# A change to a kernel

A Trainium2 kernel in raw Bass. Each change is traced through the code before it is run; then its result is given, and at the end why.

## The inputs

From the reference program:

~~~python
D_MODEL = 1024
BATCH = 1
SEQ = 1024
DEPTH = 1
DEC_BATCH = 8
DEC_SEQ = 4
PAST_LEN = 4096
PAGE_SIZE = 128
C_CONV = D_MODEL
CONV_WIDTH = 31
N_HEADS = 8
QK_NOPE = 128
QK_ROPE = 64
V_DIM = 128
Q_LORA = 384
KV_LORA = 256
ROPE_THETA = 10000.0
Q_BLOCK = 128
ATTN_SCALE = (QK_NOPE + QK_ROPE) ** -0.5
D_FF = 2816
FFN_CONV_WIDTH = 3
DN_ALPHA = (2.0 * DEPTH) ** 0.25
DN_BETA = (8.0 * DEPTH) ** -0.25
LN_EPS = 1e-5
RMS_EPS = 1e-6
SPLIT_Q = 2 * C_CONV
SPLIT_KV = SPLIT_Q + Q_LORA
SPLIT_KR = SPLIT_KV + KV_LORA
SPLIT_GATE = SPLIT_KR + QK_ROPE
IN_WIDTH = SPLIT_GATE + 2 * D_MODEL
POOL_NUM, POOL_DEN = 5, 4
kernel_name = 'hybrid_conformer_mla_convffn_deepnorm_step'
~~~

The reference program's inputs, by name, type and shape:

~~~text
x_prompt: float32 [1, 1024, 1024]
x_sample: float32 [8, 4, 1024]
cache_kv_latent: float32 [1, 320, 128, 256]
cache_k_rope: float32 [1, 320, 128, 64]
state_conv: float32 [1, 8, 30, 1024]
state_ffn_conv: float32 [1, 8, 2, 5632]
page_table: int32 [8, 32]
w_in: float32 [1, 1024, 4800]
b_in: float32 [1, 4800]
conv_dw_w: float32 [1, 31, 1024]
conv_dw_b: float32 [1, 1024]
conv_ln_g: float32 [1, 1024]
conv_ln_b: float32 [1, 1024]
w_conv_out: float32 [1, 1024, 1024]
q_norm_g: float32 [1, 384]
w_uq: float32 [1, 384, 1536]
kv_norm_g: float32 [1, 256]
w_uk: float32 [1, 256, 8, 128]
w_uv: float32 [1, 256, 8, 128]
w_mla_out: float32 [1, 1024, 1024]
w_mix_out: float32 [1, 1024, 1024]
ln1_g: float32 [1, 1024]
ln1_b: float32 [1, 1024]
w_up: float32 [1, 1024, 5632]
ffn_dw_w: float32 [1, 3, 5632]
ffn_dw_b: float32 [1, 5632]
w_down: float32 [1, 2816, 1024]
ln2_g: float32 [1, 1024]
ln2_b: float32 [1, 1024]
~~~

## The kernel

This version passes the check below. Parts that the changes do not touch are left out, as marked.

~~~python
from contextlib import ExitStack
import numpy as np
import concourse.bass as bass
from concourse import mybir
F32 = mybir.dt.float32
F32R = mybir.dt.float32r
BF16 = mybir.dt.bfloat16
I32 = mybir.dt.int32
ALU = mybir.AluOpType
ACT = mybir.ActivationFunctionType
AX = mybir.AxisListType
P = 128
D = 1024
S = 1024
NB, NT = 8, 4
NS = NB * NT
T = S + NS
CW = 31
FW = 3
H = 8
DN, DR, DV = 128, 64, 128
QL, KL = 384, 256
PAST, PAGE = 4096, 128
NPAGES = PAST // PAGE
F = 2816
SCALE = (DN + DR) ** -0.5
ALPHA = 2.0 ** 0.25
LN_EPS, RMS_EPS = 1e-5, 1e-6
C_Q = 2 * D
C_KV = C_Q + QL
C_KR = C_KV + KL
C_G = C_KR + DR
NEG = -1.0e30
MT = D // P
CH = T // 3
KT = D // P
FT = F // P
HALO = CW - 1
KEEP = HALO + NS
V_A, V_GL, V_Q, V_KV, V_KR = 0, 8, 16, 19, 21
V_GA, V_GB, V_CB, V_LG, V_LB, V_QG, V_KG, V_FB = 22, 30, 38, 46, 54, 62, 65, 67
V_L1G = V_FB + 2 * FT
V_L1B = V_L1G + MT
V_ROWS = V_L1B + MT
def program(nc, A, O):
    ctx = ExitStack()
    with ctx:
        base0 = (nc.sbuf_base + 63) // 64 * 64
        top = nc.sbuf_usable_end
        def at(name, shape, dt, off):
            size = int(np.prod(shape[1:])) * (2 if dt == BF16 else 4)
            assert base0 + off + size <= top, (name, base0 + off + size, top)
            return nc.alloc_sbuf_tensor_at(name, shape, dt, offset=base0 + off)
        def sem(name):
            return ctx.enter_context(nc.semaphore(name))
        ident = at("ident", [P, P], F32, 0)
        maskc = at("maskc", [P, P], F32, 512)
        ones = at("ones", [P, P], F32, 1024)
# ... lines 59 to 64 left out
        RAW, HL = 2, 4
# ... lines 66 to 76 left out
        XB = MT * T * 4
# ... lines 78 to 82 left out
        Y = R1 + 3 * XB
        GB = 4352
# ... lines 85 to 90 left out
        Z = R1 + 4 * XB
# ... lines 92 to 101 left out
        psx = [ctx.enter_context(nc.psum_tensor(f"ps{n}", [P, 3, 512], F32)) for n in "ab"]
        pst = ctx.enter_context(nc.psum_tensor("pst", [P, 2, 512], F32))
        def acc(j):
            return psx[j % 2][:, :, 0:CH]
        def dram(name, shape):
            return nc.dram_tensor(name, shape, F32, kind="Internal").ap()
        xt_d = dram("xt_d", [MT, P, T])
        ga_d = dram("ga_d", [MT, P, T])
        gb_d = dram("gb_d", [MT, P, T])
        z_d = dram("z_d", [6, P, T])
        ma_d = dram("ma_d", [MT, P, T])
        X0 = R1
        zbuf = at("zbuf", [P, 6, T], F32, X0)
        qnl = at("qnl", [P, 3, T], F32R, X0 + 3 * 4224)
        gab = [at(f"gab{j}", [P, T], F32, X0 + 25344 + j * 4224) for j in range(2)]
        sqb = at("sqb", [P, 5, T], F32, X0 + 33792)
        ckvh = at("ckvh", [P, 2, T], F32R, X0 + 33792)
        ckvl = at("ckvl", [P, 2, T], F32R, X0 + 42240)
        kr2 = at("kr2", [P, T], F32R, X0 + 50688)
        krl = at("krl", [P, T], F32R, X0 + 54912)
        cs = at("cs", [P, T], F32, X0 + 59136)
        rk = at("rk", [P, T], F32, X0 + 63360)
        qnh = at("qnh", [P, 3, T], F32R, Z)
        rq = at("rq", [P, T], F32, Z + 12672)
        qrt2 = at("qrt2", [P, T], F32, X0 + 54912)
        U0 = X0 + 2 * XB
        orow = [at(f"orow{j}", [P, KL + DR], F32, X0 + 25344 + j * 1280) for j in range(2)]
        qh = at("qh", [P, T], F32R, X0)
        ql = at("ql", [P, T], F32R, X0 + 4224)
        qr2 = at("qr2", [P, T], F32R, X0 + 8448)
        qrt = at("qrt", [P, T], F32, X0 + 8448)
        qrf = at("qrf", [P, T], F32, X0 + 63360)
        vt = at("vt", [P, H, T], F32, U0)
        pth = at("pth", [P, 8, 2 * P], F32R, U0 + 33792)
        ptl = at("ptl", [P, 8, 2 * P], F32R, U0 + 41984)
        knh = at("knh", [P, S], F32R, U0 + 50176)
        knl = at("knl", [P, S], F32R, U0 + 54272)
        vh = at("vh", [P, 8, P], F32R, U0 + 58368)
        vl = at("vl", [P, 8, P], F32R, U0 + 62464)
        pbuf = [at(f"pbuf{j}", [P, S], F32, (Z + 16896, Z + 20992, Z + 12672)[j]) for j in range(3)]
        qsn = at("qsn", [P, H, NS], F32, Z + 25088)
        qsr = at("qsr", [P, H, NS], F32, Z + 26112)
        cnr = at("cnr", [NS, KL], F32, Z + 27136)
        mnew = at("mnew", [H * NT, NB, NS], F32, Z + 28160)
        cnT = at("cnT", [P, 2, NS], F32, Z + 29184)
        krT = at("krT", [DR, NS], F32, Z + 29440)
        idx = at("idx", [P, NB, 4], I32, Z + 29568)
        ptb = at("ptb", [P, NB], I32, Z + 29728)
# ... lines 150 to 153 left out
        HT = H * NT
        NTL = PAST // P
        cb = [at(f"cb{j}", [P, NTL, KL], F32, X0 + j * 32768) for j in range(2)]
        A0 = U0 + XB
        rk2 = [at(f"rk{j}", [P, 512], F32R, A0 + j * 2048) for j in range(2)]
# ... lines 159 to 162 left out
        qall = at("qall", [P, 3, NB, HT], F32, A0 + 55552)
        orw = at("orw", [HT, KL], F32, Z + 29888)
        qcf = [at(f"qcf{j}", [P, 3, HT], F32, Z + 30912 + j * 384) for j in range(2)]
        mxc = [at(f"mxc{j}", [HT, 9], F32, Z + 31680 + j * 64) for j in range(2)]
# ... lines 167 to 192 left out
        FK = (FW - 1) * (1 + NB)
# ... lines 194 to 237 left out
        ga_in = [sem(f"gate_a_in{j}") for j in range(2)]
        ma_out = [sem(f"merged_a_out{j}") for j in range(2)]
        z_in = sem("z_reloaded")
        rms_sq = sem("rms_squared")
        rms_n = sem("rms_scaled")
        rms_h = sem("rms_hi_done")
        rms_l = sem("rms_lo_done")
        rms_c = sem("rms_chain")
        orow_t = sem("latent_rows_transposed")
        orow_r = sem("latent_rows_read")
        orow_out = [sem(f"latent_rows_out{j}") for j in range(2)]
        hq_in = sem("head_weights_in")
        proj_done = sem("q_projected")
# ... lines 251 to 334 left out
        def take(name, j):
            ring[name] = (j, uses[j])
            uses[j] += 1
# ... lines 338 to 353 left out
        NG = FT // 2
        PAIRS = (NG - 1) // 2
        assert NG % 2 == 1
        def kinds(g):
            return (GATE0, VAL0, GATE1, VAL1) if g == "first" else (DOWN0, DOWN1) if g == "last" else range(6)
        def blk(g, kind):
            if g in ("first", "last"):
                n = (N5 if g == "first" else N5 + 4 + 6 * (NG - 1)) + list(kinds(g)).index(kind)
                return n, n
            n = N5 + 4 + kind + 6 * g[1]
            return 12 * g[0] + n, n
        def acc5(g, kind, q, mm=0):
            if g == "first":
                return U5[q] + (kind == GATE1 or kind == VAL1)
            if g == "last":
                return U5[q] + 2 + 6 * (NG - 1) + (2 if kind == DOWN1 else 0) + mm // 2
            k = {GATE0: 0, VAL0: 0, DOWN0: 1, GATE1: 3, VAL1: 3, DOWN1: 4}[kind] + mm // 2
            return 12 * g[0] + (U5[q] + 2 + 6 * g[1] + k)
        def inner(g, kind):
            t = 1 if kind in (GATE1, VAL1) else 0
            return (t if g == "first" else 4 * g[0] + (2 + 2 * g[1] + t)), t
        w_in_v = A["w_in"].rearrange("l (k p) c -> p (l k) c", p=P)
        w_co_v = A["w_conv_out"].rearrange("l (k p) c -> p (l k) c", p=P)
        def slot3(t, n):
            return t[:, n % t.shape[1], :].rearrange("p (k c) -> p k c", c=P)
        def split(x):
            return x.rearrange("p (c n) -> p c n", n=CH)
        gate_cols = (0, D, C_G + D, C_G)
        kr_parts = ((0, 64, 0), (64, 32, 32), (96, 32, 0))
        def place(j, g):
            return (j + g + (g >= 2)) % 2
        W = psx[1][:, 2, :]
        block = ctx.enter_context(nc.Block())
        @block.sync
        def _(sp):
            for t in range(4):
                sp.dma_start(xrow[t][:, :], A["x_prompt"][0, t * P:(t + 1) * P, :]).then_inc(x_in[t], 16)
                if t == 0:
                    sp.dma_start(ident[:, :], A["c_ident"]).then_inc(c_in, 16)
            for t in range(4, 9):
                sp.wait_ge(x_hi, t - 3)
# ... lines 395 to 399 left out
            def load(n, src):
                sp.wait_ge(lo_done, n + 1)
                sp.dma_start(slot3(wraw, n % RAW), src).then_inc(raw_in[n % RAW], 16)
# ... lines 403 to 446 left out
            HQ = DN + DR
# ... lines 448 to 459 left out
            def w_next(n):
                if n < N4:
                    load(n, w_mla_v[:, :, (n - N3) * P:(n - N3 + 1) * P])
                elif n < N5:
                    load(n, w_mix_v[:, :, (n - N4) * P:(n - N4 + 1) * P])
                else:
                    c = ((n - N5) // 2) * P + ((n - N5) % 2) * F
                    load(n, w_up_v[:, :, c:c + P])
            def merge_in(m):
                sp.dma_start(tmp[m % 2][:, :], gb_d[m]).then_inc(gm_in[m % 2], 16)
                sp.dma_start(stg[m % 2][:, :], ma_d[m]).then_inc(gm_in[m % 2], 16)
            w_next(N3)
            w_next(N3 + 1)
            sp.wait_ge(vs_done, 1)
            sp.wait_ge(ma_out[0], 16 * (MT // 2 + 1))
            sp.wait_ge(ma_out[1], 16 * (MT // 2 + 1))
            for j in range(2):
                sp.wait_ge(stg_out[j], 16 * (MT + 4))
# ... lines 478 to 525 left out
            sp.wait_ge(krow_out, 16 * (NB + 1))
            sp.wait_ge(orow_out[0], 32 * 5)
            sp.wait_ge(orow_out[1], 32 * 4)
            sp.wait_ge(ffn_out, 16 * (1 + NB))
            for j in range(4):
                sp.wait_ge(y_out[j], 16 * (3 if j else 4))
        @block.scalar
        def _(act):
            def hi(n):
                act.wait_ge(raw_in[n % RAW], 16 * (n // RAW + 1))
                act.wait_ge(w_used, n + 1)
                nc.scalar.activation(whi[:, n % HL, :], wraw[:, n % RAW, :], ACT.Copy).then_inc(hi_done, 1)
            for j in range(2):
                act.sem_inc(stg_out[j], 16)
                act.sem_inc(ma_out[j], 16)
            for t in range(9):
                n = P if t < 8 else NS
# ... lines 543 to 558 left out
            nc.scalar.activation(maskb[:, :], maskc[:, :], ACT.Copy)
            nc.scalar.activation(identb[:, :], ident[:, :], ACT.Copy)
            act.wait_ge(tr_read, 5)
            with act.Fori(0, MT // 2) as i:
# ... lines 563 to 591 left out
            def read_z(name, k, j, v):
                hi(N1B + k + 2)
                q, n = ring[name]
                act.wait_ge(w_used, N1B + k + HL + 1)
                act.wait_ge(stg_out[j], 16 * (MT + k // 2 + 1))
                nc.scalar.activation(split(stg[j][:, :]), acc(q), ACT.Identity, bias=vec[:, v:v + 1]
                                     ).then_inc(free[q], 1)
                act.wait_ge(free[q], n + 2)
                act.dma_start(z_d[k], stg[j][:, :]).then_inc(stg_out[j], 16)
            def squares(ms):
                for m in ms:
                    act.wait_ge(ln_c, m + 1)
                    if m >= 2:
                        act.wait_ge(ln_s2, m)
                    nc.scalar.activation(tmp[m % 2][:, :], u[:, m, :], ACT.Square).then_inc(ln_sq, 1)
            def stat_read(name, k, dst, scale, eps=None):
                q, n = ring[name]
                act.wait_ge(stat_done, k)
                if eps is None:
                    nc.scalar.activation(split(dst), acc(q), ACT.Copy, scale=scale).then_inc(free[q], 1)
                else:
                    nc.scalar.activation(split(dst), acc(q), ACT.Sqrt, scale=scale, bias=eps).then_inc(free[q], 1)
# ... lines 614 to 643 left out
            for j in range(2):
                act.wait_ge(stg_out[j], 16 * (MT + 4))
            act.dma_start(zbuf[:, :, :], z_d.rearrange("k p n -> p k n")).then_inc(z_in, 16)
            for j in range(2):
                act.dma_start(gab[j][:, :], ga_d[j]).then_inc(ga_in[j], 16)
            act.dma_start(cs[:, :], A["c_rope"]).then_inc(cs_in, 16)
            act.wait_ge(z_in, 16)
            for k in range(5):
                nc.scalar.activation(sqb[:, k, :], zbuf[:, k if k < 2 else k + 1, :], ACT.Square).then_inc(rms_sq, 1)
            def after_ya(m):
                if m + 2 < MT:
                    hi(N1C + m + 2)
                q, n = ring[f"ya{m}"]
                act.wait_ge(free[q], n + 2)
                act.dma_start(ma_d[m], stg[m % 2][:, :]).then_inc(ma_out[m % 2], 16)
                if m + 2 < MT:
                    act.dma_start(gab[m % 2][:, :], ga_d[m + 2]).then_inc(ga_in[m % 2], 16)
            def hi_head(h, s):
                act.wait_ge(raw_in[0], 16 * h + 16 * (N2 // RAW + 1))
                act.wait_ge(hq_in, 64 * h + 64)
                act.wait_ge(w_used, 2 * h + (N2 + 1))
                nc.scalar.activation(whi[:, (N2 + 2 * s) % HL, :], wraw[:, 0, :], ACT.Copy).then_inc(hi_done, 1)
            def hi_head_v(h, s):
                act.wait_ge(raw_in[1], 16 * h + 16 * (N2 // RAW + 1))
                act.wait_ge(w_used, 2 * h + (N2 + 2))
                nc.scalar.activation(whi[:, (N2 + 1 + 2 * s) % HL, 0:2 * P], wraw[:, 1, 0:2 * P], ACT.Copy
                                     ).then_inc(hi_done, 1)
            after_ya(0)
            after_ya(1)
            stat_read("skv", 3, rk[:, :], 1.0 / KL, RMS_EPS)
            stat_read("sq", 4, rq[:, :], 1.0 / QL, RMS_EPS)
            after_ya(2)
            after_ya(3)
            act.wait_ge(cs_in, 16)
            for k in range(2):
                act.wait_ge(rms_n, k + 1)
                nc.scalar.activation(ckvh[:, k, :], zbuf[:, k, :], ACT.Copy).then_inc(rms_h, 1)
            after_ya(4)
            act.wait_ge(rms_n, 3)
            nc.scalar.activation(kr2[0:DR, :], zbuf[0:DR, 2, :], ACT.Copy).then_inc(rms_h, 1)
            nc.scalar.activation(kr2[DR:P, :], zbuf[0:DR, 2, :], ACT.Copy).then_inc(rms_h, 1)
            after_ya(5)
            for k in range(3):
                act.wait_ge(rms_n, k + 4)
                nc.scalar.activation(qnh[:, k, :], zbuf[:, k + 3, :], ACT.Copy).then_inc(rms_h, 1)
            after_ya(6)
            hi_head(0, 0)
            hi_head_v(0, 0)
            after_ya(7)
            act.dma_start(mnew[:, :, :], A["c_new"]).then_inc(smp_in, 16)
            act.dma_start(part[:, :], A["c_part"]).then_inc(smp_in, 16)
            act.dma_start(ptb[:, :], A["page_table"]).then_inc(smp_in, 16)
            act.wait_ge(ma_out[0], 16 * 5)
            act.wait_ge(ma_out[1], 16 * 5)
            for t in range(9):
                n = P if t < 8 else NS
                j = t % 2
                act.wait_ge(orow_t, t + 1)
                if t >= 2:
                    act.wait_ge(orow_out[j], 32 * (t // 2))
                if t == 8:
                    nc.scalar.activation(cnr[:, :], pst[0:n, j, 0:KL], ACT.Copy)
                nc.scalar.activation(orow[j][0:n, :], pst[0:n, j, 0:KL + DR], ACT.Copy).then_inc(orow_r, 1)
                act.wait_ge(orow_r, t + 1)
                if t < 8:
                    dc, dk = O["ckv_p"][0, 0, t * P:(t + 1) * P, :], O["kr_p"][0, 0, t * P:(t + 1) * P, :]
                else:
                    dc, dk = (O[x][0].rearrange("b t c -> (b t) c") for x in ("ckv_s", "kr_s"))
                act.dma_start(dc, orow[j][0:n, 0:KL]).then_inc(orow_out[j], 16)
                act.dma_start(dk, orow[j][0:n, KL:]).then_inc(orow_out[j], 16)
            nc.scalar.activation(cnT[:, :, :], zbuf[:, 0:2, S:], ACT.Copy)
            nc.scalar.activation(krT[:, :], zbuf[0:DR, 2, S:], ACT.Copy).then_inc(orow_r, 1)
            def cum(i):
                return i if i < 4 else 4 + 2 * (i - 4)
            def act_project(h, s):
                act.wait_ge(orow_r, 10)
                act.wait_ge(proj_done, 2 * h + 1)
                nc.scalar.activation(split(qh[:, :]), acc(0), ACT.Copy, scale=SCALE).then_inc(proj_hi, 1)
                act.wait_ge(qr_t, 3 * h + 3)
                nc.scalar.activation(qr2[0:DR, :], qrf[0:DR, :], ACT.Copy).then_inc(proj_hi, 1)
                act.wait_ge(w_used, 2 * h + (N2 + HL + 1))
                nc.scalar.activation(knh[:, :].rearrange("p (b n) -> p b n", b=2), psx[0][:, 0:2, :], ACT.Copy
                                     ).then_inc(proj_hi, 1)
            def act_values(h, s):
                act.wait_ge(w_used, 2 * h + (N2 + HL + 2))
                nc.scalar.activation(vh[:, :, :].rearrange("p (b k) n -> p b (k n)", b=2), psx[1][:, 0:2, :], ACT.Copy
                                     ).then_inc(proj_hi, 1)
            def act_head(h, s, more):
                for i in range(11):
                    if i < 8:
                        act.wait_ge(mx_done, 8 * h + (i + 1))
# ... lines 735 to 777 left out
            def evac_hi(b, j, g, first):
                act.wait_ge(ct_done, 8 * b + (g + 1))
                if g >= 2 or not first:
                    act.wait_ge(sc_done, 8 * b + (g - 1))
                nc.scalar.activation(rk2[g % 2][0:DR, :], psx[0][0:DR, 2, :], ACT.Copy).then_inc(kr_h, 1)
                nc.scalar.activation(cth[g % 2], psx[place(j, g)][:, 0:2, :], ACT.Copy).then_inc(ct_h, 1)
            def copy_scores(b, j, g):
                act.wait_ge(sc_done, 8 * b + (g + 1))
                nc.scalar.activation(sc[j][:, g * 512:(g + 1) * 512], pst[0:HT, g % 2, :], ACT.Copy).then_inc(sc_c, 1)
            def act_exp(b, j):
                act.wait_ge(mf_done, 2 * b + 2)
                act.wait_ge(sc_c, 8 * b + 8)
                nc.scalar.activation(sc[j][:, :], sc[j][:, :], ACT.Exp, bias=nms[:, j:j + 1], accum_out=rsu[:, j:j + 1]
                                     ).then_inc(ex_done, 1)
            def prob_read(b, x):
                act.wait_ge(spt_done, b + 1)
                nc.scalar.activation(px[:, :, :].rearrange("p t q -> p (t q)").rearrange("p (b n) -> p b n", b=2),
                                     psx[x][:, 0:2, :], ACT.Copy).then_inc(spt_e, 1)
            def act_sample(b, j, first=False):
                for g in range(8):
                    evac_hi(b, j, g, first)
                    if g == 1:
                        if not first:
                            act_exp(b - 1, 1 - j)
                        copy_scores(b, j, 0)
                        if not first:
                            prob_read(b - 1, (j + 2) % 2)
                    elif g > 1:
                        copy_scores(b, j, g - 1)
                copy_scores(b, j, 7)
# ... lines 808 to 912 left out
        def _(pool):
# ... lines 914 to 919 left out
            def lo(n):
                pool.wait_ge(hi_done, n + 1)
                nc.gpsimd.tensor_tensor(wlo[:, n % HL, :], wraw[:, n % RAW, :], whi[:, n % HL, :].bitcast(F32),
                                        ALU.subtract).then_inc(lo_done, 1)
# ... lines 924 to 941 left out
            def gather(b, g):
                pool.indirect_dma_start(kb[:, 8 * g:8 * g + 8, :].rearrange("p t c -> p (t c)"), None, kr_rows,
                                        bass.IndirectOffsetOnAxis(ap=idx[:, b, g:g + 1], axis=0)).then_inc(k_in[g], 16)
                if b >= 2:
                    pool.wait_ge(spv_done, 6 * (b - 2) + (2, 3, 4, 6)[g])
                pool.indirect_dma_start(cb[b % 2][:, 8 * g:8 * g + 8, :].rearrange("p t c -> p (t c)"), None, kv_rows,
                                        bass.IndirectOffsetOnAxis(ap=idx[:, b, g:g + 1], axis=0)
                                        ).then_inc(c_in_q[b % 2][g], 16)
            pool.wait_ge(idx_done, 4)
            pool.wait_ge(s_done, 8 * H)
            pool.wait_ge(pv_done, 4 * H + 1)
            pool.wait_ge(orow_out[0], 32 * 5)
            pool.wait_ge(orow_out[1], 32 * 4)
            for g in range(4):
                gather(0, g)
# ... lines 957 to 965 left out
            def pool_ffn(g):
                for kind in kinds(g):
                    n, ns = blk(g, kind)
                    pool.wait_ge(hi_done, n + 3)
                    nc.gpsimd.tensor_tensor(wlo[:, (ns + 2) % HL, :], wraw[:, (ns + 2) % RAW, :],
                                            whi[:, (ns + 2) % HL, :].bitcast(F32), ALU.subtract).then_inc(lo_done, 1)
# ... lines 972 to 981 left out
        def _(dve):
# ... lines 983 to 1003 left out
            STEPS = 5 + 2 * CW
# ... lines 1005 to 1008 left out
                    def link(ins):
                        ins.then_inc(conv_chain, 1)
                        at_[0] += 1
                        return at_[0]
                    def after(k):
                        dve.wait_ge(conv_chain, STEPS * m + k)
# ... lines 1015 to 1047 left out
            def ready(name):
                q, n = ring[name]
                dve.wait_ge(free[q], n + 2)
# ... lines 1051 to 1070 left out
            def merge_a(m):
                q, n = ring[f"ya{m}"]
                dve.wait_ge(w_used, N1C + m + HL + 1)
                dve.wait_ge(ga_in[m % 2], 16 * (m // 2 + 1))
                dve.wait_ge(ma_out[m % 2], 16 * (m // 2 + 1))
                nc.vector.tensor_tensor(split(stg[m % 2][:, :]), acc(q), split(gab[m % 2][:, :]), ALU.mult
                                        ).then_inc(free[q], 1)
# ... lines 1078 to 1086 left out
            for k in range(2):
                nc.vector.scalar_tensor_tensor(out=zbuf[:, k, :], in0=zbuf[:, k, :], scalar=vec[:, V_KG + k:V_KG + k + 1],
                                               in1=rk[:, :], op0=ALU.mult, op1=ALU.mult).then_inc(rms_n, 1)
            dve.wait_ge(cs_in, 16)
            nc.vector.tensor_tensor(qrt2[0:DR, :], zbuf[DR:P, 2, :], cs[DR:P, :], ALU.mult)
            nc.vector.tensor_tensor(zbuf[0:DR, 2, :], zbuf[0:DR, 2, :], cs[0:DR, :], ALU.mult).then_inc(rms_c, 1)
            dve.wait_ge(rms_c, 3)
            nc.vector.tensor_tensor(zbuf[0:DR, 2, :], zbuf[0:DR, 2, :], qrt2[0:DR, :], ALU.add).then_inc(rms_n, 1)
            for k in range(2):
                dve.wait_ge(rms_h, k + 1)
                nc.vector.tensor_tensor(ckvl[:, k, :], zbuf[:, k, :], ckvh[:, k, :].bitcast(F32), ALU.subtract
                                        ).then_inc(rms_l, 1)
            merge_a(4)
            for k in range(3):
                nc.vector.scalar_tensor_tensor(out=zbuf[:, k + 3, :], in0=zbuf[:, k + 3, :],
                                               scalar=vec[:, V_QG + k:V_QG + k + 1], in1=rq[:, :], op0=ALU.mult,
                                               op1=ALU.mult).then_inc(rms_n, 1)
            merge_a(5)
            dve.wait_ge(rms_h, 4)
            nc.vector.tensor_tensor(krl[0:DR, :], zbuf[0:DR, 2, :], kr2[0:DR, :].bitcast(F32), ALU.subtract
                                    ).then_inc(rms_l, 1)
            merge_a(6)
            for k in range(3):
                dve.wait_ge(rms_h, k + 5)
                nc.vector.tensor_tensor(qnl[:, k, :], zbuf[:, k + 3, :], qnh[:, k, :].bitcast(F32), ALU.subtract
                                        ).then_inc(rms_l, 1)
            merge_a(7)
            def cum(i):
                return i if i < 4 else 4 + 2 * (i - 4)
            def dve_project(h, s):
                dve.wait_ge(proj_hi, 4 * h + 1)
                nc.vector.tensor_scalar(qsn[:, bass.ds(h, 1), :].rearrange("p o n -> p (o n)"), psx[0][:, 2, CH - NS:CH],
                                        SCALE, None, ALU.mult)
                nc.vector.scalar_tensor_tensor(out=split(ql[:, :]), in0=acc(0), scalar=SCALE,
                                               in1=split(qh[:, :].bitcast(F32)), op0=ALU.mult, op1=ALU.subtract
                                               ).then_inc(free[0], 1)
                dve.wait_ge(proj_done, 2 * h + 2)
                nc.vector.scalar_tensor_tensor(out=split(qrf[0:DR, :]), in0=psx[1][0:DR, :, 0:CH], scalar=SCALE,
                                               in1=split(cs[0:DR, :]), op0=ALU.mult, op1=ALU.mult).then_inc(qr_t, 1)
                nc.vector.scalar_tensor_tensor(out=split(qrt[0:DR, :]), in0=psx[1][DR:P, :, 0:CH], scalar=SCALE,
                                               in1=split(cs[DR:P, :]), op0=ALU.mult, op1=ALU.mult).then_inc(free[1], 1)
                dve.wait_ge(free[1], 6 * h + (U2[1] + 2))
                nc.vector.tensor_tensor(qrf[0:DR, :], qrf[0:DR, :], qrt[0:DR, :], ALU.add).then_inc(qr_t, 1)
                dve.wait_ge(qr_t, 3 * h + 2)
                for r in (0, DR):
                    last = nc.vector.tensor_copy(qsr[r:r + DR, bass.ds(h, 1), :].rearrange("p o n -> p (o n)"),
                                                 qrf[0:DR, S:])
                last.then_inc(qr_t, 1)
                dve.wait_ge(proj_hi, 4 * h + 2)
                nc.vector.tensor_tensor(qr2[DR:P, :], qrf[0:DR, :], qr2[0:DR, :].bitcast(F32), ALU.subtract
                                        ).then_inc(qr_lo, 1)
                dve.wait_ge(proj_hi, 4 * h + 3)
                nc.vector.tensor_tensor(knl[:, :].rearrange("p (b n) -> p b n", b=2), psx[0][:, 0:2, :],
                                        knh[:, :].bitcast(F32).rearrange("p (b n) -> p b n", b=2), ALU.subtract
                                        ).then_inc(free[0], 1)
            def dve_values(h, s):
                dve.wait_ge(proj_hi, 4 * h + 4)
                nc.vector.tensor_tensor(vl[:, :, :].rearrange("p (b k) n -> p b (k n)", b=2), psx[1][:, 0:2, :],
                                        vh[:, :, :].bitcast(F32).rearrange("p (b k) n -> p b (k n)", b=2),
                                        ALU.subtract).then_inc(free[1], 1)
# ... lines 1147 to 1155 left out
                                                ALU.mult).then_inc(p_done, 1)
                    if i < 8:
                        dve.wait_ge(s_done, 8 * h + (i + 1))
                        src = psx[i % 2][:, :, :].rearrange("p b n -> p (b n)")[:, 0:(i + 1) * P]
                        nc.vector.reduce_max(nmx[:, i:i + 1], src, axis=AX.X, negate=True).then_inc(mx_done, 1)
                        if i == 0:
                            dve_values(h, s)
                    if i >= 2:
                        q = i - 2
                        for g in range(cum(q + 1) - cum(q)):
                            nb = min(4, q + 1 - 4 * g)
                            dve.wait_ge(pt_hi, 12 * h + (cum(q) + g + 1))
                            cols = slice((q % 2) * P, (q % 2 + 1) * P)
                            nc.vector.tensor_tensor(ptl[:, 4 * g:4 * g + nb, cols],
                                                    pst[:, (cum(q) + g) % 2, 0:nb * P].rearrange("p (k n) -> p k n", n=P),
                                                    pth[:, 4 * g:4 * g + nb, cols].bitcast(F32), ALU.subtract
                                                    ).then_inc(pt_lo, 1)
                if more:
                    dve_project(h + 1, 1 - s)
            dve.sem_inc(pt_lo, 2)
            dve.wait_ge(orow_r, 10)
            dve_project(0, 0)
            dve.wait_ge(smp_in, 16 * 3)
            for g in range(4):
                nc.vector.tensor_scalar(idx[:, :, g], ptb[:, :], 16.0, part[:, g:g + 1],
                                        ALU.mult, ALU.add).then_inc(idx_done, 1)
            with dve.Fori(0, H // 2 - 1) as i:
                for s in range(2):
                    dve_head(2 * i + s, s, True)
            dve_head(H - 2, 0, True)
            dve_head(H - 1, 1, False)
            dve.wait_ge(pv_done, 4 * H + 1)
            hbt = lambda x: x.rearrange("p (h b t) -> p b h t", h=H, b=NB)
            nc.vector.tensor_copy(qall[:, 2, :, :].rearrange("p b (h t) -> p b h t", h=H),
                                  hbt(qsr[:, :, :].rearrange("p h n -> p (h n)"))).then_inc(ql_c, 1)
            for j in range(2):
                nc.vector.tensor_scalar(qc[j][:, :, HT:], ident[:, HT:].unsqueeze(1).to_broadcast([P, 6, P - HT]), 0.0,
                                        None, ALU.mult).then_inc(qc_done, 1)
            dve.wait_ge(ql_p, 1)
            for k in range(2):
                nc.vector.tensor_copy(qall[:, k, :, :].rearrange("p b (h t) -> p b h t", h=H),
                                      hbt(psx[0][:, 0, k * H * NS:(k + 1) * H * NS])).then_inc(ql_c, 1)
            def queries(b, j):
                src = qall[:, :, bass.ds(b, 1), :].rearrange("p k o n -> p k (o n)")
                nc.vector.tensor_copy(qc[j][:, 0:3, 0:HT], src).then_inc(qc_done, 1)
                dve.wait_ge(qc_done, 3 * b + 3)
                nc.vector.tensor_tensor(qc[j][:, 3:6, 0:HT], src, qc[j][:, 0:3, 0:HT].bitcast(F32), ALU.subtract
                                        ).then_inc(qc_done, 1)
                nc.vector.tensor_copy(qcf[j][:, :, :], src).then_inc(qc_done, 1)
            def out_read(b):
                return nc.vector.tensor_copy(ol[:, :, bass.ds(b, 1), :].rearrange("p k o n -> p k (o n)"),
                                             W[:, 320:320 + 2 * HT].rearrange("p (k n) -> p k n", k=2))
            def evac_lo(j, b, g):
                dve.wait_ge(kr_h, 8 * b + (g + 1))
                nc.vector.tensor_tensor(rk2[g % 2][DR:P, :], psx[0][0:DR, 2, :], rk2[g % 2][0:DR, :].bitcast(F32),
                                        ALU.subtract).then_inc(kr_l, 1)
                dve.wait_ge(ct_h, 8 * b + (g + 1))
                nc.vector.tensor_tensor(ctl[g % 2], psx[place(j, g)][:, 0:2, :], cth[g % 2].bitcast(F32),
                                        ALU.subtract).then_inc(ct_l, 1)
            def chunk_max(b, j, g):
                dve.wait_ge(sc_c, 8 * b + (g + 1))
                nc.vector.reduce_max(mxc[j][:, g:g + 1], sc[j][:, g * 512:(g + 1) * 512], axis=AX.X).then_inc(mx_c, 1)
            def scale_out(b, j):
                dve.wait_ge(spv_done, 6 * b + 6)
                nc.vector.tensor_scalar(orw[:, :], W[0:HT, 0:KL], ris[:, j:j + 1], None, ALU.mult).then_inc(or_done, 1)
            def inverse_sum(b, j):
                dve.wait_ge(spt_done, b + 1)
                nc.vector.reciprocal(ris[:, j:j + 1], rsu[:, j:j + 1])
                nc.vector.tensor_copy(pn[:, :], W[0:NS, 288:288 + HT]).then_inc(pn_e, 1)
# ... lines 1225 to 1266 left out
            def merged_lo(m):
                dve.wait_ge(mh_done, m + 1)
                nc.vector.tensor_tensor(mgl[:, m, :], mt[m % 2][:, :], mgh[:, m, :].bitcast(F32), ALU.subtract
                                        ).then_inc(ml_done, 1)
# ... lines 1271 to 1339 left out
            def ffn_mult(g, kind):
                q, t = inner(g, kind)
                dve.wait_ge(si_done, q + 1)
                dve.wait_ge(h_chain, 12 * q + 24)
                nc.vector.tensor_tensor(hb[1][:, :], hb[0][:, :], hb[1][:, :], ALU.mult).then_inc(f_done, 1)
            def ffn_lo(g, kind):
                q, t = inner(g, kind)
                p_ = 0 if g == "first" else (1 + g[1]) % 2
                dve.wait_ge(fh_done, q + 1)
                nc.vector.tensor_tensor(fl[p_][:, t, :], hb[1][:, :], fh[p_][:, t, :].bitcast(F32), ALU.subtract
                                        ).then_inc(fl_done, 1)
            def down_add(g, kind, mm):
                n, ns = blk(g, kind)
                j2 = 2 * (NG - 1) if g == "last" else 4 * g[0] + 2 * g[1]
                half_ = 1 if kind == DOWN1 else 0
                if mm < 3:
                    dve.wait_ge(dn_done, 3 * j2 + (3 * half_ + mm + 1))
                else:
                    dve.wait_ge(w_used, n + (HL + 1))
                m = 4 * half_ + mm
                q = mm % 2
                nc.vector.tensor_tensor(split(res[:, m, :]), split(res[:, m, :]), acc(q), ALU.add).then_inc(free[q], 1)
# ... lines 1362 to 1409 left out
            def y_gain(t):
                n = P if t < 8 else NS
                dve.wait_ge(y_n, t + 1)
                nc.vector.tensor_tensor(yrow[t % 4][0:n, :], yrow[t % 4][0:n, :], g2[0:n, :], ALU.mult).then_inc(y_g, 1)
# ... lines 1414 to 1419 left out
        def _(pe):
            def product(n, j, hi_x, lo_x, ks=KT, stop_inc=w_used, parts=None):
                wh, wl = slot3(whi, n), slot3(wlo, n)
                out = psx[j]
                for k in range(ks):
                    if parts is not None:
                        pe.wait_ge(parts, k + 1)
                    for w, x in ((wh, hi_x), (wh, lo_x), (wl, hi_x)):
                        for c in range(3):
                            last = nc.tensor.matmul(out[:, c, 0:CH], w[:, k, :], x[:, k, c * CH:(c + 1) * CH],
                                                    start=(k == 0 and x is hi_x and w is wh),
                                                    stop=(k == ks - 1 and w is wl))
                last.then_inc(stop_inc, 1)
            def ready(name):
                q, n = ring[name]
                pe.wait_ge(free[q], n + 1)
                return q
            def column_sums(q, xs):
                for i, x in enumerate(xs):
                    for c in range(3):
                        last = nc.tensor.matmul(psx[q][:, c, 0:CH], ones[:, :], x[:, c * CH:(c + 1) * CH],
                                                start=(i == 0), stop=(i == len(xs) - 1))
                last.then_inc(stat_done, 1)
            pe.sem_inc(w_used, HL)
            pe.wait_ge(c_in, 16)
            for t in range(9):
# ... lines 1446 to 1449 left out
                for k in range(MT):
                    last = nc.tensor.transpose(dst[:, k, 0:n], xrow[t % 4][0:n, k * P:(k + 1) * P], ident[0:n, 0:n])
                last.then_inc(xt_ready, 1)
            pe.wait_ge(v_in, 16 * 15)
            nc.tensor.transpose(pst[:, 0, 0:V_ROWS], vrow[0:V_ROWS, :], ident[0:V_ROWS, 0:V_ROWS])
            for h in range(2):
                n = CW * MT // 2
                nc.tensor.transpose(pst[:, 0, 128 + h * n:128 + (h + 1) * n], crow[0:n, h, :], ident[0:n, 0:n])
            for h in range(2):
                n = FW * FT
                last = nc.tensor.transpose(pst[:, 0, 376 + h * n:376 + (h + 1) * n], frow[0:n, h, :], ident[0:n, 0:n])
            last.then_inc(tr_done, 1)
            pe.wait_ge(st_in, 16)
            n = NB * HALO // 2
            for r in range(4):
                if r:
                    pe.wait_ge(tr_read, r)
                for mh in range(4):
                    m, h = 2 * r + mh // 2, mh % 2
                    last = nc.tensor.transpose(pst[:, (r + 1) % 2, mh * n:(mh + 1) * n],
                                               strows[:, h, m * P:(m + 1) * P], ident[0:n, 0:n])
                last.then_inc(tr_done, 1)
            pe.wait_ge(x_hi, 9)
# ... lines 1473 to 1479 left out
            def weighed(n, name, hi_x, lo_x, parts=None):
                pe.wait_ge(lo_done, n + RAW + 1)
                product(n, ready(name), hi_x, lo_x, parts=parts)
            weighed(N1B, "kv0", xh, xl)
            weighed(N1B + 1, "kv1", xh, xl)
            weighed(N1B + 2, "kr", xh, xl)
            pe.wait_ge(conv_done, MT + 2)
            column_sums(ready("mean"), [s1])
            for m in range(MT):
                if m >= 2:
                    pe.wait_ge(keep_rd, m - 1)
                nc.tensor.transpose(pst[0:HALO, m % 2, 0:P], keep[:, m, 0:HALO], ident[:, :])
                nc.tensor.transpose(pst[0:NS, m % 2, P:2 * P], keep[:, m, HALO:], ident[:, :]).then_inc(keep_tr, 1)
            weighed(N1B + 3, "q0", xh, xl)
            pe.wait_ge(ln_s2, MT + 1)
            column_sums(ready("var"), [s1])
            weighed(N1B + 4, "q1", xh, xl)
            weighed(N1B + 5, "q2", xh, xl)
            weighed(N1C, "ya0", sh, sl, sl_done)
            weighed(N1C + 1, "ya1", sh, sl)
            pe.wait_ge(rms_sq, 2)
            column_sums(ready("skv"), [sqb[:, k, :] for k in range(2)])
            pe.wait_ge(rms_sq, 5)
            column_sums(ready("sq"), [sqb[:, k, :] for k in range(2, 5)])
            for m in range(2, MT):
                weighed(N1C + m, f"ya{m}", sh, sl)
            pe.wait_ge(rms_n, 3)
            for t in range(9):
                n = P if t < 8 else NS
                j = t % 2
                if t >= 2:
                    pe.wait_ge(orow_r, t - 1)
                for k in range(2):
                    nc.tensor.transpose(pst[0:n, j, k * P:(k + 1) * P], zbuf[:, k, t * P:t * P + n], ident[:, :])
                nc.tensor.transpose(pst[0:n, j, KL:KL + DR], zbuf[0:DR, 2, t * P:t * P + n], ident[0:DR, 0:DR]
                                    ).then_inc(orow_t, 1)
            def cum(i):
                return i if i < 4 else 4 + 2 * (i - 4)
            def mm3(out, pairs, first=True, last=True):
                steps = [(w, x) for wh, wl, xh_, xl_ in pairs for w, x in ((wh, xh_), (wh, xl_), (wl, xh_))]
                for k, (w, x) in enumerate(steps):
                    r = nc.tensor.matmul(out, w, x, start=first and k == 0, stop=last and k == len(steps) - 1)
                return r
            def pe_project(h, s):
                wh, wl = slot3(whi, N2 + 2 * s), slot3(wlo, N2 + 2 * s)
                pe.wait_ge(lo_done, 2 * h + (N2 + RAW + 1))
                for q in range(2):
                    pe.wait_ge(free[q], 6 * h + (U2[q] + 1))
                    if q == 0:
                        pe.wait_ge(o_read, 4 * h + 1)
                    for c in range(3):
                        cols = slice(c * CH, (c + 1) * CH)
                        last = mm3(psx[q][:, c, 0:CH], [(wh[:, 3 * q + k, :], wl[:, 3 * q + k, :], qnh[:, k, cols],
                                                         qnl[:, k, cols]) for k in range(3)])
                    last.then_inc(proj_done, 1)
                pe.wait_ge(free[0], 6 * h + (U2[0] + 2))
                for c in range(2):
# ... lines 1537 to 1540 left out
            def pe_values(h, s):
                wh, wl = slot3(whi, N2 + 1 + 2 * s), slot3(wlo, N2 + 1 + 2 * s)
                pe.wait_ge(lo_done, 2 * h + (N2 + RAW + 2))
                pe.wait_ge(free[1], 6 * h + (U2[1] + 2))
                for t in range(8):
                    cols = slice(t * P, (t + 1) * P)
                    last = mm3(psx[1][:, t // 4, (t % 4) * P:(t % 4 + 1) * P],
                               [(ckvh[:, k, cols], ckvl[:, k, cols], wh[:, k, :], wl[:, k, :]) for k in range(2)])
                last.then_inc(w_used, 1)
            def pe_head(h, s, more):
                for i in range(11):
# ... lines 1552 to 1585 left out
                    if 2 <= i <= 9:
                        q = i - 2
                        pe.wait_ge(p_done, 8 * h + (q + 1))
                        for g in range(cum(q + 1) - cum(q)):
                            pe.wait_ge(pt_lo, 12 * h + (cum(q) + g + 1))
                            for k in range(4 * g, min(4 * g + 4, q + 1)):
                                last = nc.tensor.transpose(pst[:, (cum(q) + g) % 2, (k % 4) * P:(k % 4 + 1) * P],
                                                           pbuf[q % 3][:, k * P:(k + 1) * P], ident[:, :])
                            last.then_inc(t_done, 1)
                if more:
                    pe_values(h + 1, 1 - s)
            pe.wait_ge(rms_l, 6)
            pe.wait_ge(orow_r, 9)
            pe.sem_inc(t_done, 3)
            pe.sem_inc(pv_done, 1)
# ... lines 1601 to 1609 left out
            for r in range(4):
                if r >= 2:
                    pe.wait_ge(ql_r, r - 1)
                for v in range(4):
                    h, k = 2 * r + v // 2, v % 2
                    last = nc.tensor.transpose(pst[:, r % 2, v * P:(v + 1) * P], wukp[:, k, h * DN:(h + 1) * DN], ident[:, :])
                last.then_inc(ql_t, 1)
            pe.wait_ge(ql_r, 4)
# ... lines 1618 to 1626 left out
            def head(b, j, new=True, out=True):
# ... lines 1628 to 1635 left out
                if out:
                    for k in range(2):
                        last = nc.tensor.transpose(W[:, 320 + k * HT:320 + (k + 1) * HT], orw[:, k * P:(k + 1) * P],
                                                   ident[0:HT, 0:HT])
                last.then_inc(nw_done, 1)
            def turn(b, j, g, first, half):
# ... lines 1642 to 1649 left out
                for v in range(4):
                    for k in range(2):
                        if v == 3 and k == 1:
                            if g or not first:
                                pe.wait_ge(kr_l, 8 * b + g)
                            if g == 2 and not first:
                                pe.wait_ge(ex_done, b)
                                pe.wait_ge(nw_read, b + 1)
                        nc.tensor.transpose(dst[:, k, v * P:(v + 1) * P], cb[j][:, 4 * g + v, k * P:(k + 1) * P], ident[:, :])
                for v in range(4):
                    last = nc.tensor.transpose(psx[0][0:DR, 2, v * P:(v + 1) * P], kb[:, 4 * g + v, :], ident[:, :])
                last.then_inc(ct_done, 1)
            def scores(b, j, g, first):
# ... lines 1663 to 1675 left out
            def prob_turn(b, j, x):
                for t in range(NTL):
                    nc.tensor.transpose(psx[x][:, t // 16, (t % 16) * HT:(t % 16 + 1) * HT], sc[j][:, t * P:(t + 1) * P],
                                        ident[0:HT, 0:HT])
                nc.tensor.transpose(W[0:NS, 288:288 + HT], sc[j][:, PAST:], ident[0:HT, 0:HT]).then_inc(spt_done, 1)
            def values(b, j, v):
                if v == 0:
                    pe.wait_ge(spt_e, b + 1)
                    pe.wait_ge(pn_e, b + 1)
                for t in range(6 * v, min(6 * v + 6, NTL + 1)):
                    w, x = (px[:, t, :], cb[j][:, t, :]) if t < NTL else (pn[:, :], cnr[:, :])
                    last = nc.tensor.matmul(W[0:HT, 0:KL], w, x, start=t == 0, stop=t == NTL)
                last.then_inc(spv_done, 1)
            def pe_sample(b, j, half, first=False, second=False):
                head(b, j, out=not (first or second))
                turn(b, j, 0, first, half)
                turn(b, j, 1, first, half)
                for g in range(8):
                    scores(b, j, g, first)
                    if g >= 2 and not first:
                        values(b - 1, 1 - j, g - 2)
                    if g + 2 < 8:
                        turn(b, j, g + 2, first, half)
                    if g == 0 and not first:
                        prob_turn(b - 1, 1 - j, j)
# ... lines 1701 to 1727 left out
            for r in range(2):
                lo_, hi_ = 32 * r, min(2 * FT, 32 * (r + 1))
                for f in range(lo_, hi_):
                    n = NB * (FW - 1)
                    last = nc.tensor.transpose(pst[:, r, (f - lo_) * n:(f - lo_ + 1) * n], frows[:, f * P:(f + 1) * P],
                                               ident[0:n, 0:n])
                last.then_inc(pf_t, 1)
            pe.wait_ge(l1_s, MT + 1)
# ... lines 1736 to 1738 left out
            def up(g, kind, parts=None):
                n, ns = blk(g, kind)
                v = 1 if kind in (VAL0, VAL1) else 0
                pe.wait_ge(lo_done, n + (RAW + 1))
                pe.wait_ge(free[v], acc5(g, kind, v) + 1)
                product(ns, v, x1h, x1l, parts=parts)
# ... lines 1745 to 1763 left out
            def pe_ffn(g):
                for kind in kinds(g):
                    if kind in (DOWN0, DOWN1):
                        down(g, kind)
                    else:
                        up(g, kind, l1_l if g == "first" and kind == GATE0 else None)
# ... lines 1770 to 1776 left out
            for r in range(FT // 2):
                if r >= 2:
                    pe.wait_ge(kf_r, r - 1)
                for v in range(4):
                    last = nc.tensor.transpose(pst[0:FK, r % 2, v * P:(v + 1) * P], kf[:, 4 * r + v, :], ident[:, :])
                last.then_inc(kf_t, 1)
            for q in range(2):
                pe.wait_ge(free[q], U5[q] + 2 + 6 * (NG - 1) + 4 + 1)
            for t in range(9):
# ... lines 1786 to 1788 left out
                for m in range(MT):
                    last = nc.tensor.transpose(psx[j][0:n, m // 4, (m % 4) * P:(m % 4 + 1) * P],
                                               res[:, m, t * P:t * P + n], ident[:, :])
                last.then_inc(y_t, 1)
_INS = ["x_prompt", "x_sample", "cache_kv_latent", "cache_k_rope", "state_conv", "state_ffn_conv", "page_table",
# ... lines 1794 to 1796 left out
_OUTS = [("y_p", (1, S, D)), ("y_s", (NB, NT, D)), ("ckv_p", (1, 1, S, KL)), ("kr_p", (1, 1, S, DR)),
         ("conv_p", (1, 1, CW - 1, D)), ("ffn_p", (1, 1, FW - 1, 2 * F)), ("ckv_s", (1, NB, NT, KL)),
         ("kr_s", (1, NB, NT, DR)), ("conv_s", (1, NB, CW - 1, D)), ("ffn_s", (1, NB, FW - 1, 2 * F))]
def constants():
    inv = (np.float32(1.0) / np.power(np.float32(10000.0), np.arange(0, DR, 2, dtype=np.float32) / np.float32(DR)))
    pos = np.concatenate([np.arange(S), np.tile(PAST + np.arange(NT), NB)]).astype(np.float32)
# ... lines 1803 to 1814 left out
def kernel(**inputs):
# ... lines 1816 to 1819 left out
    for name, a in [(n, inputs[n]) for n in _INS] + list(constants().items()):
# ... lines 1821 to 1824 left out
        ins[name] = nc.dram_tensor(f"in_{name}", a.shape, mybir.dt.from_np(a.dtype), kind="ExternalInput").ap()
    for name, shape in _OUTS:
        outs[name] = nc.dram_tensor(f"out_{name}", shape, F32, kind="ExternalOutput").ap()
# ... lines 1828 to 1831 left out
~~~

## The check

Each version is built for the chip and then run in the instruction-level simulator with its race detector on. The run must end, and the outputs must be finite and agree with the reference within bounds. A version can fail by a data race, a semaphore race, a deadlock, NaN or inf, wrong values, a read of memory that it has not written, or a refusal by the build. The simulator fills memory that was never written with NaN and refuses most reads of bytes that still belong to an earlier tile. The race detector takes semaphore waits and drains, with what follows from them, as order. Queue order serves between TensorE's matmuls and transposes, except in the row-tile case below; on another engine it does not order a compute instruction's write after an earlier compute instruction's read, whatever the distance. It also counts as data races, when nothing orders them, two engines on one PSUM bank and 32-partition quadrant, reads included; two matmuls from different row tiles of one tiling mode into one bank and quadrant; and two Pool instructions in which different Q7 cores both read or both write the same 16 partitions, the cores being counted from each operand's start partition. A wait on an engine's compute instruction covers its earlier compute instructions. Most reads of SBUF or PSUM bytes last written under another tensor's name are refused, padding included.

## Change 1, to the kernel above

~~~diff
--- before.py
+++ after.py
@@ -125,7 +125,7 @@
         rq = at("rq", [P, T], F32, Z + 12672)
         qrt2 = at("qrt2", [P, T], F32, X0 + 54912)
         U0 = X0 + 2 * XB
-        orow = [at(f"orow{j}", [P, KL + DR], F32, X0 + 25344 + j * 1280) for j in range(2)]
+        orow = [at(f"orow{j}", [P, KL + DR], F32, (Z + 25344, Z + 29888)[j]) for j in range(2)]
         qh = at("qh", [P, T], F32R, X0)
         ql = at("ql", [P, T], F32R, X0 + 4224)
         qr2 = at("qr2", [P, T], F32R, X0 + 8448)
@@ -668,6 +668,23 @@
                 act.wait_ge(w_used, 2 * h + (N2 + 2))
                 nc.scalar.activation(whi[:, (N2 + 1 + 2 * s) % HL, 0:2 * P], wraw[:, 1, 0:2 * P], ACT.Copy
                                      ).then_inc(hi_done, 1)
+            def latent_rows(ts):
+                for t in ts:
+                    n = P if t < 8 else NS
+                    j = t % 2
+                    act.wait_ge(orow_t, t + 1)
+                    if t >= 2:
+                        act.wait_ge(orow_out[j], 32 * (t // 2))
+                    if t == 8:
+                        nc.scalar.activation(cnr[:, :], pst[0:n, j, 0:KL], ACT.Copy)
+                    nc.scalar.activation(orow[j][0:n, :], pst[0:n, j, 0:KL + DR], ACT.Copy).then_inc(orow_r, 1)
+                    act.wait_ge(orow_r, t + 1)
+                    if t < 8:
+                        dc, dk = O["ckv_p"][0, 0, t * P:(t + 1) * P, :], O["kr_p"][0, 0, t * P:(t + 1) * P, :]
+                    else:
+                        dc, dk = (O[x][0].rearrange("b t c -> (b t) c") for x in ("ckv_s", "kr_s"))
+                    act.dma_start(dc, orow[j][0:n, 0:KL]).then_inc(orow_out[j], 16)
+                    act.dma_start(dk, orow[j][0:n, KL:]).then_inc(orow_out[j], 16)
             after_ya(0)
             after_ya(1)
             stat_read("skv", 3, rk[:, :], 1.0 / KL, RMS_EPS)
@@ -682,35 +699,21 @@
             act.wait_ge(rms_n, 3)
             nc.scalar.activation(kr2[0:DR, :], zbuf[0:DR, 2, :], ACT.Copy).then_inc(rms_h, 1)
             nc.scalar.activation(kr2[DR:P, :], zbuf[0:DR, 2, :], ACT.Copy).then_inc(rms_h, 1)
+            latent_rows((0, 1))
             after_ya(5)
             for k in range(3):
                 act.wait_ge(rms_n, k + 4)
                 nc.scalar.activation(qnh[:, k, :], zbuf[:, k + 3, :], ACT.Copy).then_inc(rms_h, 1)
+            latent_rows((2, 3))
             after_ya(6)
+            latent_rows((4, 5))
             hi_head(0, 0)
             hi_head_v(0, 0)
             after_ya(7)
             act.dma_start(mnew[:, :, :], A["c_new"]).then_inc(smp_in, 16)
             act.dma_start(part[:, :], A["c_part"]).then_inc(smp_in, 16)
             act.dma_start(ptb[:, :], A["page_table"]).then_inc(smp_in, 16)
-            act.wait_ge(ma_out[0], 16 * 5)
-            act.wait_ge(ma_out[1], 16 * 5)
-            for t in range(9):
-                n = P if t < 8 else NS
-                j = t % 2
-                act.wait_ge(orow_t, t + 1)
-                if t >= 2:
-                    act.wait_ge(orow_out[j], 32 * (t // 2))
-                if t == 8:
-                    nc.scalar.activation(cnr[:, :], pst[0:n, j, 0:KL], ACT.Copy)
-                nc.scalar.activation(orow[j][0:n, :], pst[0:n, j, 0:KL + DR], ACT.Copy).then_inc(orow_r, 1)
-                act.wait_ge(orow_r, t + 1)
-                if t < 8:
-                    dc, dk = O["ckv_p"][0, 0, t * P:(t + 1) * P, :], O["kr_p"][0, 0, t * P:(t + 1) * P, :]
-                else:
-                    dc, dk = (O[x][0].rearrange("b t c -> (b t) c") for x in ("ckv_s", "kr_s"))
-                act.dma_start(dc, orow[j][0:n, 0:KL]).then_inc(orow_out[j], 16)
-                act.dma_start(dk, orow[j][0:n, KL:]).then_inc(orow_out[j], 16)
+            latent_rows((6, 7, 8))
             nc.scalar.activation(cnT[:, :, :], zbuf[:, 0:2, S:], ACT.Copy)
             nc.scalar.activation(krT[:, :], zbuf[0:DR, 2, S:], ACT.Copy).then_inc(orow_r, 1)
             def cum(i):
@@ -1174,6 +1177,7 @@
                     dve_project(h + 1, 1 - s)
             dve.sem_inc(pt_lo, 2)
             dve.wait_ge(orow_r, 10)
+            dve.wait_ge(orow_out[0], 32 * 5)
             dve_project(0, 0)
             dve.wait_ge(smp_in, 16 * 3)
             for g in range(4):
@@ -1501,18 +1505,21 @@
             column_sums(ready("skv"), [sqb[:, k, :] for k in range(2)])
             pe.wait_ge(rms_sq, 5)
             column_sums(ready("sq"), [sqb[:, k, :] for k in range(2, 5)])
+            def latent_rows(ts):
+                for t in ts:
+                    n = P if t < 8 else NS
+                    j = t % 2
+                    if t >= 2:
+                        pe.wait_ge(orow_r, t - 1)
+                    for k in range(2):
+                        nc.tensor.transpose(pst[0:n, j, k * P:(k + 1) * P], zbuf[:, k, t * P:t * P + n], ident[:, :])
+                    nc.tensor.transpose(pst[0:n, j, KL:KL + DR], zbuf[0:DR, 2, t * P:t * P + n], ident[0:DR, 0:DR]
+                                        ).then_inc(orow_t, 1)
             for m in range(2, MT):
                 weighed(N1C + m, f"ya{m}", sh, sl)
-            pe.wait_ge(rms_n, 3)
-            for t in range(9):
-                n = P if t < 8 else NS
-                j = t % 2
-                if t >= 2:
-                    pe.wait_ge(orow_r, t - 1)
-                for k in range(2):
-                    nc.tensor.transpose(pst[0:n, j, k * P:(k + 1) * P], zbuf[:, k, t * P:t * P + n], ident[:, :])
-                nc.tensor.transpose(pst[0:n, j, KL:KL + DR], zbuf[0:DR, 2, t * P:t * P + n], ident[0:DR, 0:DR]
-                                    ).then_inc(orow_t, 1)
+                if m >= 4:
+                    pe.wait_ge(rms_n, 3)
+                    latent_rows(((0, 1), (2, 3), (4, 5), (6, 7, 8))[m - 4])
             def cum(i):
                 return i if i < 4 else 4 + 2 * (i - 4)
             def mm3(out, pairs, first=True, last=True):
~~~

### Trace

1. The diff, hunk by hunk.
   - Address hunk: `orow[0]` and `orow[1]`, [128, 320] F32 (1280 bytes), move from X0+25344 and X0+26624 to Z+25344 and Z+29888.
   - ACT hunk: the row body becomes `latent_rows(ts)`, called as (0,1), (2,3), (4,5), (6,7,8) among the `after_ya` calls. It uses `pst` banks 0/1, `orow_t`, `orow_r` and `orow_out`. The two waits `act.wait_ge(ma_out[0], 16 * 5)` and `act.wait_ge(ma_out[1], 16 * 5)` go with the old block.
   - DVE hunk: `dve.wait_ge(orow_out[0], 32 * 5)` is added before `dve_project(0, 0)`.
   - PE hunk: the nine row transposes are spread after `ya4` to `ya7`, each group behind `rms_n >= 3`.

2. Does the interleave deadlock? PE finishes ya4, then waits `rms_n` 3. DVE gives 3 before `merge_a(4)`, the first two from `rk`, which ACT fills right after `after_ya(1)`. PE writes t=0 and t=1 with no `orow_r` wait. ACT passes `after_ya(4)` (DVE merges ya4 after `rms_h` 1 and 2, both issued earlier by ACT), copies `kr2` twice, and reads t=0,1. PE's ya5 needs weight N1C+5, whose `hi` is in `after_ya(3)`. PE t=2 waits `orow_r` 1 and t=3 waits 2, both given by ACT's first group. ACT's `after_ya(5)` needs `merge_a(5)`, which follows the three `qn` scalings and no ACT item still ahead.

3. Middle and last trips. ACT group (2,3) needs `orow_t` 4, given after ya5. `merge_a(6)` stands behind `rms_h` 4, raised by ACT's second `kr2` copy before the first group. PE t=4,5 wait `orow_r` 3 and 4, from ACT's group (2,3), ahead of `after_ya(6)`. Weight N1C+7 was made hi in `after_ya(5)`, so ya7 can run. PE t=6 waits 5, t=7 waits 6, t=8 waits 7. `hi_head(0, 0)` waits `w_used` N2+1 = N1C+9, reached when ya4 ends (4 + N1C + 5). `hi_head_v` needs N1C+10, at ya5. No cycle appears in the printed lines.

4. Do counts still agree? `orow_r` rises once for each of nine rows and once for `krT`: 10, as `dve.wait_ge(orow_r, 10)` wants. `orow_out[0]` takes rows 0,2,4,6,8: 5 × 32 = 160. `orow_out[1]` takes 1,3,5,7: 128. ACT at t=8 waits 32*4 = 128 on slot 0, exactly the completion of its four earlier rows. The reuse counts hold.

5. PSUM. Row t goes to `pst` bank t % 2. PE t=2 rewrites bank 0 only after `orow_r` 1; ACT is then on bank 1. At t=8 both ACT reads of bank 0 follow `orow_t` 9, and the next PE use waits `orow_r` 9. The ya products use `psx`, other banks. The earlier `keep` transposes use `pst` as well; their readers are in left-out lines, so their order against the earlier t=0 is not printed. The operands and dtypes of the transposes are unchanged and legal.

6. Are the transposed bytes final at ya4? `zbuf[:, 0:2]` and `zbuf[0:DR, 2]` are final at `rms_n` 3. Afterwards DVE writes only `zbuf[:, k + 3, :]`. The bytes are only read beside the transposes, so this closes.

7. New neighbours of slot 0: Z+25344 to Z+26624. `qsn` is Z+25088 to Z+26112 and `qsr` Z+26112 to Z+27136; both are first written in `dve_project(0, 0)`. DMA still reading row 8 or 6 would clash, but the added `orow_out[0] >= 160` stands before it. `cnr` starts at Z+27136, outside. The clash is closed for this slot.

8. New neighbours of slot 1: Z+29888 to Z+31168. `ptb` ends at Z+29760, below it. `orw` is Z+29888 to Z+30912 and `qcf[0]` Z+30912 to Z+31296. Who orders the row-7 output DMA, whose completion brings `orow_out[1]` to 128, before `nc.vector.tensor_copy(qcf[j][:, :, :], src)` for b=0? DVE waits only on slot 0. ACT's last wait on slot 1 is 32*3 = 96 at t=7. Pool waits 128 before `gather(0, g)`, and SP at the end. A path from Pool's gathers to the first `queries` would need a DVE wait before that call, whose surroundings are partly left out. The path is doubtful, not disproved.

9. What did the removed `ma_out` waits guard? Each semaphore starts at 16 and gains 16 for each of four stores, reaching 80 = 16*5. The stores read `stg[m % 2]`. `merge_a(7)` waits only 64, which covers the m=5 store, not the m=7 store. In the old code ACT waited 80 on both before the rows, and `orow_r` 10 carried that on to DVE; ACT's own later writes to `pbuf` stood behind it too.

10. Does any later write land on `stg`? Its declaration is left out. `stg` must live beside `zbuf`, `gab`, `sqb`, `qrt2`, `cs`, `rk` (all of X0 to X0+67584), `sh`/`sl`, and `qnh`/`rq` (Z to Z+16896). Two [128, 1056] F32 buffers take 8448 bytes, and Z+16896+8448 = Z+25344, the very address picked for the new slot 0, although `qsn` begins 256 bytes lower. That fits `stg` at Z+16896 to Z+25344, an inference. Then `pbuf[0]` (Z+16896 to Z+20992) and `pbuf[1]` overlay it, and `qsn`, Z+25088 on, overlays the last 256 bytes of `stg[1]`.

11. Is there a substitute order? The `ma_d[7]` store is issued on ACT's queue just before rows 6 to 8. DVE then waits `orow_out[0]` 160, a completion of later DMAs of that queue. The Trainium skill's DMA page states completion is not FIFO per issuing engine, and gives the full completion count of the DMA concerned as the order a kernel has. It also says a strongly ordered increment follows earlier writes of its SDMA engine, so silicon may well be safe here; the check's detector counts waits on semaphores. The only printed `ma_out` waits left at 80 are SP's, far later before `merge_in`. So the m=7 read of `stg[1]` is unordered with the `qsn` write in `dve_project(0, 0)`, and the m=6 read with the first `pbuf[0]` write.

12. Weighing. The interleave, the counts, PSUM and slot 0 hold. Two openings remain: the lost `ma_out` waits before the `qsn` and `pbuf` writes, and `qcf[0]` over row 7 of `orow[1]` with no DVE wait on `orow_out[1]`. The first is met earlier. Both rest partly on unseen lines (the address of `stg`, the DVE waits before the first `queries`). The forecast is a data race, an output DMA still reading an SBUF buffer that a compute engine overwrites.

Verdict before the run: it fails with a data race (chance of passing: 32 in 100).

### Result

The version passed the check.

## Why change 1 passed

A near version failed with a data race:

~~~text
RaceCondition: Single-core race (core 0)
WRITE(orow0_106) without proper synchronization with prior op READ(stg1_82) that updates merged_a_out1 to 48, but this WRITE only waited on merged_a_out1 >= 32. The prior op is SDMA packets on HWDGE queue of Activation (qActDynamicHW) engines 0,1,2,3,4,5,6,7,8,9,10,11,12,13,14,15 (#41 on engine 0).
Prior Instruction I-1007 : ACT DMACopy wait:S[acc_read_b]>=28 out=[dt.float32@ma_d_set+405504:[[1056, 128], [1, 1056]]] in=[dt.float32@stg1_82_set:[[1056, 128], [1, 1056]]] queue=qActDynamicHW mode=Copy oob_is_err=True cce_op=AluOpType.bypass single_packet=False ant_dge_precooked=True  update:S[merged_a_out1]+=16
[cut]
~~~

From that version to this one:

~~~diff
--- before.py
+++ after.py
@@ -126,5 +126,5 @@
         qrt2 = at("qrt2", [P, T], F32, X0 + 54912)
         U0 = X0 + 2 * XB
-        orow = [at(f"orow{j}", [P, KL + DR], F32, (Z + 25088, Z + 29888)[j]) for j in range(2)]
+        orow = [at(f"orow{j}", [P, KL + DR], F32, (Z + 25344, Z + 29888)[j]) for j in range(2)]
         qh = at("qh", [P, T], F32R, X0)
         ql = at("ql", [P, T], F32R, X0 + 4224)
~~~

The tightest place is the new address of `orow[0]`. Rows 0 and 1 are now copied out after `after_ya(4)`, while the `ma_d` stores may still read `stg`. The passing version starts at `Z + 25344`. The near version started at `Z + 25088` and raced with `stg1`, so `stg[1]` reaches past Z+25088; the pass fits an end at or below Z+25344.

The message's numbers match. `merged_a_out1` starts at 16, the m=1 store makes 32 and the m=3 store makes 48. `merge_a(3)` waits `16 * (m // 2 + 1)` = 32, so nothing awaits the m=3 store before row 0. In the old code `act.wait_ge(ma_out[1], 16 * 5)` stood before every row.

Later overlays (`qsn`, `pbuf[0]`, `qcf[0]`) stand behind `dve.wait_ge(orow_out[0], 32 * 5)`. Row 8's DMAs are issued on ACT's queue after the m=7 store and row 7. With 32 rows they use 16 engines, and by the Trainium skill's DMA page each engine's semaphore increment lands only after that engine's earlier writes. Full 160 therefore likely covers those reads too. No run isolates this wait (not run). The deciding rule, a wait covering the DMA's read before its bytes are overwritten, comes from the message.

On a chip. No chip run of this version is shown, and a pass in the simulator leaves that open.

The trace in hindsight. Step 11 went wrong. It recalled "completion is not FIFO per issuing engine" and took `orow_out[0]` 160 as no substitute for `ma_out` 80, assuming the detector counts only direct waits. The skill's warning concerns a later DMA on fewer engines. Here the last rows have 128 and 32 partitions, both divisible by 16, so all 16 engines post after their earlier writes; step 11 mentioned that increment but set it aside.

Step 8 left `qcf[0]` over row 7 of `orow[1]` open. The same wait likely closes it, since row 8 is issued after row 7. The passing version shows neither fault in the check.

Step 7 looked for slot 0's neighbours only among the latent and query buffers. Step 10 did place `stg[1]` up to Z+25344, which the near run supports, but used it only against `qsn` and the `pbuf` buffers and never named the live m=3 store beside rows 0 and 1 as the risk this address avoids.

To carry over. When output rows are moved ahead of a removed DMA-completion wait, check the new buffer's bytes against every store still in flight. Before calling the wait lost, check whether a full wait on a later DMA of that queue, using all 16 engines, covers it.
